# A change to a kernel

A Trainium2 kernel in raw Bass. Each change is traced through the code before it is run; then its result is given, and at the end why.

## The inputs

From the reference program:

~~~python
D_MODEL = 1024
BATCH = 1
SEQ = 256
DEPTH = 2
N_A_LAYERS = DEPTH // 2
N_B_LAYERS = DEPTH - N_A_LAYERS
POOL_WINDOWS = (2, 4, 8, 16)
N_POOL_GROUPS = len(POOL_WINDOWS)
POOL_GROUP = D_MODEL // N_POOL_GROUPS
HEAD_DIM = 64
N_HEADS = D_MODEL // HEAD_DIM
MOBA_BLOCK = 256
MOBA_TOPK = 3
Q_BLOCK = 128
NUM_BUCKETS = 32
MAX_DISTANCE = 128
D_FF = -(-8 * D_MODEL // (3 * 256)) * 256
EPS = 1e-6
N_MIXERS = 4
N_HEADS_GROUP = D_MODEL // (N_MIXERS * HEAD_DIM)
GROUP_WIDTH = N_HEADS_GROUP * HEAD_DIM
MIX_WIDTH = N_MIXERS * GROUP_WIDTH
Q_BLK = 128
GRID_W = 64
NA_ROWS = 8
NA_COLS = 16
DIFF_QK_DIM = HEAD_DIM // 2
DIL_PATTERNS = ((128, 1), (512, 4), (2048, 16))
MLA_Q_RANK = D_MODEL // 4
MLA_KV_RANK = D_MODEL // 8
MLA_NOPE = HEAD_DIM
MLA_ROPE = HEAD_DIM // 2
MLA_V = HEAD_DIM
ROPE_THETA = 10000.0
T5_BUCKETS = 32
T5_MAX_DIST = 1024
T5_HEADS = 2 * N_HEADS_GROUP
D_FF_2 = ((8 * D_MODEL + 3 * 256 - 1) // (3 * 256)) * 256
_drawn_inputs = setup_inputs
def setup_inputs(seed=0):
    out = dict(first_inputs(seed))
    for name, value in second_inputs(seed + 1).items():
        if name != "x":
            out[name + "_2"] = value
    return out
def setup_inputs(seed=0):
    import zlib
    import numpy as np
    out = dict(_drawn_inputs(seed))
    spreads = {}
    factors = {'kv_norm': 2.668, 'na_rpb_2': 4.45, 'mla_q_norm_2': 8.0, 'mla_kv_norm_2': 6.864}
    for name, (base, spread) in spreads.items():
        noise = np.random.default_rng([zlib.crc32(name.encode()), seed]).standard_normal(out[name].shape)
        drawn = base * np.exp(spread * noise) if base else spread * noise
        out[name] = __import__('jax').numpy.asarray(drawn.astype(out[name].dtype))
    for name, factor in factors.items():
        out[name] = (out[name] * factor).astype(out[name].dtype)
    return out
~~~

## The kernel

This version passes the check below. Parts that the changes do not touch are left out, as marked.

~~~python
import math
from contextlib import ExitStack
import numpy as np
import concourse.bass as bass
from concourse import mybir
F32 = mybir.dt.float32
F32R = mybir.dt.float32r
ALU = mybir.AluOpType
ACT = mybir.ActivationFunctionType
AX_X = mybir.AxisListType.X
P = 128
T = 256
D = 1024
TT = T // P
# ... lines 15 to 18 left out
NB = DFF // FB
# ... lines 20 to 32 left out
FFN_U = [1, 50, 98, 146]
MOBA_U = 34
MIX_U = [83, 131]
N_UNITS = 179
# ... lines 37 to 49 left out
def shape_constants():
# ... lines 51 to 76 left out
    first = np.clip(c - 8, 0, 48)[:, None]
    inside = (c[None, :] >= first) & (c[None, :] < first + 16)
# ... lines 79 to 86 left out
def moba_script():
    s = [("q_norm",)]
    def unit(n):
        return [("unit", n), ("split", n + 2), ("proj", n)]
    s += unit(0) + [("kv_norm",)] + unit(1) + [("kv_h",)]
    for n in range(2, 6):
        s += unit(n)
    def S(*x):
        return [("S", i) for i in x] + [("N", i) for i in x]
    def TH(*x):
        return [("T", i) for i in x]
# ... lines 98 to 104 stand in the diff
def mix_script():
    s = []
    def unit(n):
        return [("unit", n), ("split", n + 2), ("proj", n)]
    def S(*x):
        return [("S", i) for i in x]
    def N(*x):
        return [("N", i) for i in x]
    def TH(*x):
        return [("T", i) for i in x]
    def V(*x):
# ... lines 116 to 129 stand in the diff
    with ctx:
        def sb(name, shape, dt=F32):
            return ctx.enter_context(nc.sbuf_tensor(name, shape, dt))
# ... lines 133 to 137 left out
        x = sb("x", [P, TT, D])
        xn = sb("xn", [P, TT, D])
# ... lines 140 to 147 left out
        vg = sb("vg", [P, 2, TT, 4 * HD])
# ... lines 149 to 154 left out
        msq = sb("msq", [P, 8])
        rstd = sb("rstd", [P, 8])
        neghalf = sb("neghalf", [P, 8])
# ... lines 158 to 167 left out
        rope = sb("rope", [P, 2, T])
# ... lines 169 to 183 left out
        def latq(t):
            return xn[:, 0, t * MLA_QR:(t + 1) * MLA_QR]
        def latkv(t):
            return xn[:, 0, 2 * MLA_QR + t * MLA_KVR:2 * MLA_QR + (t + 1) * MLA_KVR]
        latT = xn[:, 1, 0:768].rearrange("p (c t) -> p c t", c=3)
        ropet = pt[:, 2:4, :]
# ... lines 190 to 195 left out
        bank = [ctx.enter_context(nc.psum_tensor(f"bank{i}", [P, HALF], F32)) for i in range(8)]
# ... lines 197 to 200 left out
        hi_ready, lo_ready, units_used = sem("hi_ready"), sem("lo_ready"), sem("units_used")
# ... lines 202 to 210 left out
        x_ready, squares, msq_ready, rstd_ready = sem("x_ready"), sem("squares"), sem("msq_ready"), sem("rstd_ready")
        xn_ready, xT_ready, hT_hi, hT_lo = sem("xn_ready"), sem("xT_ready"), sem("hT_hi"), sem("hT_lo")
        acc_ready = sem("acc_ready")
        silu_ready, glu_ready, act_hi, act_ready = sem("silu_ready"), sem("glu_ready"), sem("act_hi"), sem("act_ready")
        proj_out = sem("proj_out")
# ... lines 216 to 225 left out
        NORM_X = {0: 0, 1: 1, 2: 2, 3: 2, 4: 3, 5: 4, 6: 5, 7: 6, 8: 7, 9: 8, 10: 9}
# ... lines 227 to 229 left out
        GAIN_SRC = {0: a["norm_mixer"][0], 1: a["norm_ffn"][0], 2: a["norm_mixer"][1], 3: a["kv_norm"],
                    4: a["norm_ffn"][1], 5: a["final_norm"], 6: a["attn_norm_2"][0], 7: a["ffn_norm_2"][0],
# ... lines 232 to 237 stand in the diff
        def stage_items(layer):
            return 16 + 20 * layer, 16 + 17 * layer, 12 + 9 * layer
# ... lines 240 to 243 left out
        for l in range(2):
            i0, q0, _ = stage_items(l)
            nt = 0
            for ev in mix_script():
                if ev[0] == "T":
                    first = item_of_head(ev[1])
                    for i in range(first, first + (2 if 8 <= ev[1] < 12 else 1)):
                        freed[i0 + i] = q0 + nt + 1
                if ev[0] in ("T", "diff_T"):
                    nt += 1
        for i in range(8, 56):
            T_BEFORE[i] = freed[i - 8]
        def down_from(tile, start, n):
            ap = tile[:, 0:n]
            return bass.AP(ap.tensor, ap.offset + start, [list(ap.ap[0]), [-1, n]])
        def kr_parts(dst, src):
            d = dst[:, 0:KC * 192].rearrange("p (k n) -> p k n", k=KC)
            s = src[:, 0:KC * 160].rearrange("p (k n) -> p k n", k=KC)
            return [(d[:, :, 0:160], s[:, :, 0:160]), (d[:, :, 160:176], s[:, :, 144:160]),
                    (d[:, :, 176:192], s[:, :, 128:144])]
# ... lines 264 to 292 left out
        def _(sp):
            def load(src, n, b=0, slot=None):
                if not (isinstance(n, int) and n < SLOTS and isinstance(b, int)):
                    sp.wait_ge(lo_ready, n - 2 + 3 * b)
# ... lines 297 to 301 left out
                sp.dma_start(dst, src).then_inc(raw_in[s], 16)
            def load_gain(j):
                if j >= 2:
                    prev = j - 2
                    if prev == 5:
                        sp.wait_ge(x_ready, 4 * 5)
# ... lines 308 to 327 left out
            sp.dma_start(rope[64:128, :, :], c["c_rope"]).then_inc(small_in, 16)
# ... lines 329 to 421 left out
            for t in range(TT):
# ... lines 423 to 427 left out
        def _(pool):
            pool.memset(neghalf[:, :], -0.5).then_inc(consts_set, 1)
            pool.wait_ge(consts_set, 1)
# ... lines 431 to 438 stand in the diff
                    pool.wait_ge(small_in, 16 * 16)
                for q in range(2):
# ... lines 441 to 443 left out
            def mix(l):
                pool.wait_ge(mla_ms, l + 1)
                pool.tensor_tensor(rstd[:, 2:6], msq[:, 2:6], neghalf[:, 0:4], ALU.pow).then_inc(mla_rs, 1)
# ... lines 447 to 454 stand in the diff
            mix(1)
            rsqrt(8)
            rsqrt(9)
        @block.scalar
        def _(act):
            def split(n, b=0):
                s = slot_of(n)
                act.wait_ge(raw_in[s], 16 * (n // SLOTS + 1 + b))
                if not (isinstance(b, int) and n + 3 * b < SLOTS):
                    act.wait_ge(units_used, n - 2 + 3 * b)
                if n in (MIX_U[0] + 1, MIX_U[1] + 1):
                    for dst, src in kr_parts(whi[:, s, :], raw[:, s, :]):
                        i = act.activation(dst, src, ACT.Copy)
                    i.then_inc(hi_ready, 1)
                else:
# ... lines 470 to 481 stand in the diff
                dst = o_hi if j == 2 else h_hi
# ... lines 483 to 493 stand in the diff
            def ffn(f):
                u0, e0 = FFN_U[f], NB * f
                norm([1, 4, 7, 9][f])
# ... lines 497 to 500 left out
                def silu(b, par):
                    act.wait_ge(units_used, u0 + 3 * b)
                    act.wait_ge(glu_ready, e0 + b)
                    act.activation(sil, bank[2 * par][:, :], ACT.Silu).then_inc(silu_ready, 1)
                split(u0 + 2)
                split(u0 + 3)
                act.wait_ge(units_used, u0 + 1)
                if e0:
                    act.wait_ge(glu_ready, e0)
# ... lines 510 to 512 left out
                def block_steps(b, par):
                    for k in (1, 2, 3):
                        split(u0 + k, b)
# ... lines 516 to 518 left out
                    block_steps(b, 0)
                    block_steps(b + 1, 1)
                n = u0 + 3 * (NB - 1)
# ... lines 522 to 530 stand in the diff
            def exps(i, item, biased, width0=T):
                act.wait_ge(maxed, i + 1)
                s = i % 8
                for q in range(2):
                    w = width0 if q == 0 else T
                    src = pr[:, s, q, 0:w] if biased else bank[i % 2][:, q * T:q * T + w]
                    e = act.activation(pr[:, s, q, 0:w], src, ACT.Exp, bias=negmax[:, s, q:q + 1],
# ... lines 538 to 544 left out
            def o_copy(no, nheads, bk, chunk):
                act.wait_ge(pv_done, nheads)
                act.activation(o_hi[:, chunk:chunk + 2, :], bank[bk][:, :].rearrange("p (c k) -> p c k", c=2),
                               ACT.Copy).then_inc(out_hi, 1)
            for t in range(TT):
                for h in range(2):
                    square(0, t, h)
# ... lines 552 to 554 left out
            split(0)
            for k in range(4):
                if k == 1:
                    split(1)
                act.wait_ge(pool_d, k + 1)
                act.activation(h_hi[:, 2 * k:2 * k + 2, :], bank[k][:, :].rearrange("p (c k) -> p c k", c=2),
                               ACT.Copy).then_inc(hT_hi, 1)
            split(2)
            ffn(0)
# ... lines 564 to 570 stand in the diff
                    split(MOBA_U + ev[1])
                elif k == "proj" and ev[1] < 12:
                    n = ev[1]
                    par = ((n - 4) // 2) % 2
                    bk = bank[4 + n % 2]
                    if n < 4:
                        proj_copy(n, MOBA_U + n, qall[:, 2 * n:2 * n + 2, :].rearrange("p a b -> p (a b)"), bk[:, :], HD ** -0.5)
                    elif n % 2 == 0:
                        if n >= 8:
                            act.wait_ge(scores, 4 * ((n - 4) // 2) - 4)
                        proj_copy(n, MOBA_U + n, kg[:, par].rearrange("p a b -> p (a b)"), bk[:, :])
                    else:
                        if n >= 9:
                            act.wait_ge(pv_done, 4 * ((n - 4) // 2) - 4)
                        proj_copy(n, MOBA_U + n, vg[:, par].rearrange("p a b -> p (a b)"), bk[:, :])
                elif k == "S":
# ... lines 587 to 589 left out
                elif k == "O":
# ... lines 591 to 593 left out
            def mix(l):
                i0, q0, p0 = stage_items(l)
                hd0 = 16 + 16 * l
# ... lines 597 to 605 stand in the diff
                    if k == "split":
                        split(u0 + ev[1])
                    elif k == "proj":
                        n = ev[1]
                        bk = bank[(6 if n < 2 else 4) + n % 2]
                        if n == 0:
                            act.wait_ge(units_used, u0 + 1)
                            act.wait_ge(squares, 4 * NORM_X[6 + 2 * l] + 4)
                            for t in range(TT):
                                if l or t:
                                    act.wait_ge(mla_sq, 4 * l + t)
                                act.activation(junk[:, 0:MLA_QR], bk[:, t * T:t * T + MLA_QR], ACT.Square, scale=MLA_QR ** -0.5,
                                               accum_out=msm[:, t:t + 1]).then_inc(mla_sq, 1)
                        elif n == 1:
                            act.wait_ge(units_used, u0 + 2)
                            for t in range(TT):
                                act.wait_ge(mla_sq, 4 * l + 2 + t)
                                act.activation(junk[:, 0:MLA_KVR], bk[:, t * P:t * P + P], ACT.Square, scale=MLA_KVR ** -0.5,
                                               accum_out=msm[:, 2 + t:3 + t]).then_inc(mla_sq, 1)
                        elif n < 11:
# ... lines 626 to 635 left out
                            proj_copy(n, u0 + n, dst, bk[:, :], scale)
                    elif k == "mla_T":
                        act.wait_ge(small_in, 16 * 16)
                        act.wait_ge(mla_t, l + 1)
                        for cc in range(3):
                            src = bank[0][:, cc * T:(cc + 1) * T] if cc < 2 else bank[1][:, 0:T]
# ... lines 642 to 678 left out
        def _(dve):
# ... lines 680 to 684 left out
            def split(n, b=0):
                s = slot_of(n)
                dve.wait_ge(hi_ready, n + 1 + 3 * b)
                if n in (MIX_U[0] + 1, MIX_U[1] + 1):
                    parts = zip(kr_parts(wlo[:, s, :], raw[:, s, :]), kr_parts(whi[:, s, :], raw[:, s, :]))
                    for (dst, src), (hi, _) in parts:
                        i = dve.tensor_tensor(dst, src, hi.bitcast(F32), ALU.subtract)
                    i.then_inc(lo_ready, 1)
                else:
                    dve.tensor_tensor(wlo[:, s, :], raw[:, s, :], whi[:, s, :].bitcast(F32), ALU.subtract).then_inc(lo_ready, 1)
            def add_residual(version, t, h):
                if (t, h) == (1, 1):
                    dve.wait_ge(units_used, LAST_U[version] + 1)
                else:
                    dve.wait_ge(acc_ready, 3 * ACC_NO[version] + 2 * t + h + 1)
                if version == 1 and (t, h) == (0, 0):
                    dve.wait_ge(small_in, 16 * 16)
                xs = x[:, t, h * HALF:(h + 1) * HALF]
                acc = bank[ACC[2 * t + h]][:, :]
                if version == 1:
                    tmp = pr[:, 7, :, :].rearrange("p a b -> p (a b)")
                    if t or h:
                        dve.wait_ge(x_ready, 2 * t + h)
                    then_wait(dve.tensor_tensor(tmp, acc, pt[:, h, :], ALU.mult))
                    dve.tensor_tensor(xs, xs, tmp, ALU.add).then_inc(x_ready, 1)
# ... lines 710 to 723 stand in the diff
                dst = x if j == 5 else xn
                done = x_ready if j == 5 else fin if j == 10 else xn_ready
                dve.scalar_tensor_tensor(out=dst[:, t, cols], in0=x[:, t, cols], scalar=rstd[:, t:t + 1],
                                         in1=gains[:, j % 2, cols], op0=ALU.mult, op1=ALU.mult).then_inc(done, 1)
            def h_lo_out(j, t, h):
                dst, hi = (o_lo, o_hi) if j == 2 else (h_lo, h_hi)
                dve.wait_ge(hT_hi, 4 * HT_NO[j] + 2 * t + h + 1)
                cols = (slice(None), slice(4 * h, 4 * h + 4), slice(t * P, (t + 1) * P))
                dve.tensor_tensor(dst[cols], bank[2 * t + h][:, :].rearrange("p (c k) -> p c k", c=4),
                                  hi[cols].bitcast(F32), ALU.subtract).then_inc(hT_lo, 1)
            def norm(j):
                v = NORM_X[j]
# ... lines 736 to 749 stand in the diff
                dve.wait_ge(small_in, 16 * 16)
                for l in range(2):
                    for r in range(2):
                        dve.tensor_tensor_reduce(lam_in[:, l, 64 * r:64 * r + 32], lam_in[:, l, 64 * r:64 * r + 32],
                                                 lam_in[:, l, 64 * r + 32:64 * r + 64], 1.0, 0.0, ALU.mult, ALU.add,
                                                 lam_s[:, l, r:r + 1]).then_inc(lam_r, 1)
                for l in range(2):
# ... lines 757 to 759 left out
                    dve.tensor_scalar(subln_s[:, l:l + 1], subln[:, l:l + 1], 1.0 - init, None, ALU.mult).then_inc(lam_done, 1)
                dve.wait_ge(lam_done, 2)
            def ffn(f):
                u0, e0 = FFN_U[f], NB * f
                norm([1, 4, 7, 9][f])
                split(u0 + 1)
                if f == 0:
                    lambdas()
                def glu(b, par):
                    dve.wait_ge(silu_ready, e0 + b + 1)
                    if not (isinstance(b, int) and e0 + b == 0):
                        dve.wait_ge(act_ready, e0 + b)
                    dve.wait_ge(units_used, (u0 + 2 if isinstance(b, int) and b == 0 else u0 + 1 + 3 * b))
                    up = ACC[1] if isinstance(b, int) and b == 0 else 2 * par + 1
                    dve.tensor_tensor(act32, sil, bank[up][:, :], ALU.mult).then_inc(glu_ready, 1)
                    dve.wait_ge(glu_ready, e0 + b + 1)
# ... lines 776 to 780 left out
                    dve.wait_ge(act_hi, e0 + b + 1)
                    dve.tensor_tensor(lo, act32, hi.bitcast(F32), ALU.subtract).then_inc(act_ready, 1)
# ... lines 783 to 813 left out
            def normal(i, width0=T, lam=None):
# ... lines 815 to 822 left out
                else:
                    then_wait(dve.tensor_scalar(rsum[:, s, :], rsum[:, s, :], lam, None, ALU.mult))
# ... lines 825 to 848 left out
            for ev in moba_script():
                k = ev[0]
                if k == "q_norm":
                    norm(2)
                    split(MOBA_U + 1)
                elif k == "kv_norm":
                    for t in range(TT):
                        for h in range(2):
                            normalise(3, t, h)
                elif k == "kv_h":
                    for t in range(TT):
                        for h in range(2):
                            h_lo_out(3, t, h)
                elif k == "split" and ev[1] < 17:
                    split(MOBA_U + ev[1])
                elif k == "S":
# ... lines 865 to 868 left out
                elif k == "N":
                    normal(ev[1], P)
                elif k == "O":
                    g = ev[1]
# ... lines 873 to 896 stand in the diff
                i0, q0, p0 = stage_items(l)
                u0 = MIX_U[l]
                if l == 0:
                    final_norm_1()
                else:
                    norm(8)
                split(u0 + 1)
                for ev in mix_script():
                    k = ev[0]
                    if k == "split" and ev[1] < 16:
                        split(u0 + ev[1])
                    elif k == "proj" and ev[1] == 1:
                        dve.wait_ge(mla_sq, 4 * l + 4)
                        dve.tensor_scalar(msq[:, 2:6], msm[:, 0:4], EPS, None, ALU.add).then_inc(mla_ms, 1)
                        dve.wait_ge(mla_rs, l + 1)
                        for t in range(TT):
                            dve.tensor_scalar(latq(t), bank[6][:, t * T:(t + 1) * T], rstd[:, 2 + t:3 + t], None, ALU.mult)
                            e = dve.tensor_scalar(latkv(t), bank[7][:, t * P:(t + 1) * P], rstd[:, 4 + t:5 + t], None, ALU.mult)
                        e.then_inc(mla_lat, 1)
                        for r in range(2):
                            rr = slice(64 + 32 * r, 96 + 32 * r)
                            e = dve.tensor_tensor(ropet[64:96, r, 0:T], bank[7][rr, T:2 * T], rope[rr, 1, :], ALU.mult)
                        e.then_inc(mla_rope, 1)
                        dve.wait_ge(mla_rope, 4 * l + 1)
                        if l:
                            dve.wait_ge(scores, i0 - 16)
                        dve.tensor_tensor(qall[64:96, 4:8, :], ropet[64:96, 0, 0:T].unsqueeze(1).broadcast_to([32, 4, T]),
                                          ropet[64:96, 1, 0:T].unsqueeze(1).broadcast_to([32, 4, T]), ALU.add).then_inc(mla_rope, 1)
                    elif k == "mla_G":
                        dve.wait_ge(mla_g, 3 * l + 1)
                        dve.wait_ge(mla_rope, 4 * l + 2)
                        for c2 in range(2):
                            for r in range(2):
                                rr = slice(64 + 32 * r, 96 + 32 * r)
                                e = dve.tensor_tensor(ropet[64:96, r, :].rearrange("p (c k) -> p c k", c=2),
                                                      bank[c2][rr, :].rearrange("p (c k) -> p c k", c=2),
                                                      rope[rr, 0, :].unsqueeze(1).broadcast_to([32, 2, T]), ALU.mult)
                            then_wait(e)
                            e = dve.tensor_tensor(qall[64:96, 2 * c2:2 * c2 + 2, :],
                                                  ropet[64:96, 0, :].rearrange("p (c k) -> p c k", c=2),
                                                  ropet[64:96, 1, :].rearrange("p (c k) -> p c k", c=2), ALU.add)
                            e.then_inc(mla_rope, 1)
                            dve.wait_ge(mla_rope, 4 * l + 3 + c2)
                    elif k == "S":
# ... lines 941 to 953 left out
                    elif k == "N":
# ... lines 955 to 957 left out
                    elif k == "diff_stats":
# ... lines 959 to 962 left out
                    elif k == "diff_norm":
                        dve.wait_ge(d_rs, l + 1)
                        dve.tensor_tensor(dno.rearrange("p (g n) -> p g n", n=HD), bank[6][:, :].rearrange("p (g n) -> p g n", n=HD),
                                          drs[:, :].unsqueeze(2).broadcast_to([P, 8, HD]), ALU.mult).then_inc(d_n, 1)
                    elif k == "diff_T":
                        q = q0 + T_DIFF
                        dve.wait_ge(pt_ready, q + 1)
                        dve.scalar_tensor_tensor(out=o_lo[:, 2:4, :].rearrange("p a b -> p (a b)"), in0=bank[2 + q % 2][:, :],
                                                 scalar=subln_s[:, l:l + 1],
                                                 in1=o_hi[:, 2:4, :].bitcast(F32).rearrange("p a b -> p (a b)"),
                                                 op0=ALU.mult, op1=ALU.subtract).then_inc(out_lo, 1)
                    elif k == "O":
                        g = ev[1]
                        o_low(OUT_HI[l][g], [6, 7, None, 0][g], MIX_OUT_CHUNK[g])
            mix(0)
# ... lines 978 to 993 stand in the diff
                pe.matmul(dst, ahi, bhi, start=first, stop=False)
                pe.matmul(dst, ahi, blo, start=False, stop=False)
                return pe.matmul(dst, alo, bhi, start=False, stop=last)
# ... lines 997 to 1002 left out
            def feature_major(n, bk, toks, j, src):
                hi, lo = w8(n)
                for kc in range(KC):
                    mm = three(bank[bk][:, j * T + toks.start:j * T + toks.stop],
                               hi[:, kc, j * P:(j + 1) * P], lo[:, kc, j * P:(j + 1) * P],
                               src[0][:, kc, toks], src[1][:, kc, toks], kc == 0, kc == KC - 1)
                return mm
            def first_feature_major(n, bk, src, j):
                hi, lo = w8(n)
                pe.wait_ge(lo_ready, n + 1)
                for kc in range(KC):
                    if kc % 4 == 0:
                        pe.wait_ge(hT_hi, 4 * HT_NO[j] + 3 + kc // 4)
                    for w in (hi, lo):
                        pe.matmul(bank[bk][:, 0:T], w[:, kc, 0:P], src[0][:, kc, :], start=(kc == 0 and w is hi), stop=False)
                wait_h(j, 1)
                for kc in range(KC):
                    pe.matmul(bank[bk][:, 0:T], hi[:, kc, 0:P], src[1][:, kc, :], start=False, stop=(kc == KC - 1))
                return feature_major(n, bk, ALL, 1, src)
            def first_token_major(n, bk, t, j):
                hi, lo = w8(n)
                pe.wait_ge(lo_ready, n + 1)
                dst = bank[bk][:, t * FB:(t + 1) * FB]
# ... lines 1026 to 1034 left out
            def token_major(n, bk, col, width, t, src, wcols, total=FB):
                hi, lo = w8(n, total)
                for kc in range(KC):
# ... lines 1038 to 1046 stand in the diff
                                       src[1][:, chunks + k, t * P:(t + 1) * P], hi[:, k, h * HALF:(h + 1) * HALF],
                                       lo[:, k, h * HALF:(h + 1) * HALF], first and k == 0, last and k == 1)
                        if last and (t, h) != (1, 1):
                            mm.then_inc(acc_ready, 1)
                return mm
            def used(bump):
                bump.then_inc(units_used, 1)
            def transposes(j, t):
                for h in range(2):
                    pe.wait_ge(xn_ready, 4 * XN_NO[j] + 2 * t + h + 1)
                    if HT_NO[j] == 3:
                        pe.wait_ge(hT_lo, 4 * 2 + 2 * t + h + 1)
                    for k in range(4):
                        mm = pe.transpose(bank[2 * t + h][:, k * P:(k + 1) * P],
                                          xn[:, t, (4 * h + k) * P:(4 * h + k + 1) * P], ident[:, :])
                    mm.then_inc(xT_ready, 1)
            H = (h_hi, h_lo)
            O = (o_hi, o_lo)
# ... lines 1065 to 1083 left out
            pe.wait_ge(lo_ready, 1)
# ... lines 1085 to 1097 left out
            def ffn(f):
                u0, e0 = FFN_U[f], NB * f
# ... lines 1100 to 1104 left out
                used(first_feature_major(u0, ACC[0], H, j))
                pe.wait_ge(lo_ready, u0 + 2)
                for jj in range(2):
                    mm = feature_major(u0 + 1, ACC[1], ALL, jj, H)
                used(mm)
                def gate_up(b, par, off):
                    for u in range(2):
                        pe.wait_ge(lo_ready, u0 + 3 * b + u)
                        if off >= 2:
                            pe.wait_ge(glu_ready, e0 + b - 1)
                        for jj in range(2):
                            mm = feature_major(u0 - 1 + u, 2 * par + u, ALL, jj, H)
                        used(mm)
                def down(b, par, k, first=False, last=False):
                    pe.wait_ge(act_ready, e0 + b + 1)
                    pe.wait_ge(lo_ready, k + 1)
                    used_slot = (u0 + 1) if not last else (u0 + 3 * NB - 1)
                    return residual(used_slot, 2 * par, O, first, last)
                gate_up(1, 1, 1)
                used(down(0, 0, u0 + 4, first=True))
                with pe.Fori(2, NB - 1, 2) as b:
                    gate_up(b, 0, 2)
                    used(down(b - 1, 1, u0 + 1 + 3 * b))
                    gate_up(b + 1, 1, 2)
# ... lines 1129 to 1136 stand in the diff
                    pe.wait_ge(exped, i - 1)
                for qt in range(2):
                    w = P if causal and qt == 0 else T
# ... lines 1140 to 1152 left out
            def head_out(head, q, h, bk, v, causal):
# ... lines 1154 to 1157 left out
                pe.matmul(bank[bk][rows, c0:c0 + T], v[:, 0, h * HD:(h + 1) * HD], p[:, 0:T], start=True, stop=False)
                if causal:
                    mm = pe.matmul(bank[bk][rows, c0 + P:c0 + T], v[:, 1, h * HD:(h + 1) * HD], p[:, T:T + P], start=False, stop=True)
                else:
                    mm = pe.matmul(bank[bk][rows, c0:c0 + T], v[:, 1, h * HD:(h + 1) * HD], p[:, T:2 * T], start=False, stop=True)
                mm.then_inc(pv_done, 1)
            for ev in moba_script():
                k = ev[0]
                if k == "q_norm":
                    for t in range(TT):
                        transposes(2, t)
                elif k == "kv_h":
                    for t in range(TT):
                        transposes(3, t)
                elif k == "unit":
                    n = ev[1]
                    u = MOBA_U + n
                    pe.wait_ge(lo_ready, u + 1)
                    if n < 12:
                        if n >= 2:
                            pe.wait_ge(proj_out, n - 1)
                        if n == 4:
                            wait_h(3, 1)
                        for x2 in range(2):
                            if n == 0:
                                mm = first_feature_major(u, 4, O, 2) if x2 == 0 else mm
                            elif n < 4:
                                mm = feature_major(u, 4 + n % 2, ALL, x2, O)
# ... lines 1186 to 1189 left out
                        used(mm)
                    else:
                        if n == 12:
                            pe.wait_ge(proj_out, 12)
                        pe.wait_ge(out_lo, 3 if n == 12 else n - 11)
                        mm = residual(u, 2 * (n - 12), O, n == 12, n == 15)
                        used(mm)
                elif k == "S":
# ... lines 1198 to 1200 left out
                    pe.wait_ge(proj_out, 5 + 2 * g)
# ... lines 1202 to 1205 left out
                elif k == "V":
                    i = ev[1]
                    g = i // 4
                    if i % 4 == 0:
                        pe.wait_ge(proj_out, 6 + 2 * g)
# ... lines 1211 to 1216 left out
            def mix(l):
                i0, q0, p0 = stage_items(l)
# ... lines 1219 to 1225 stand in the diff
                    k = ev[0]
                    if k == "unit":
                        n = ev[1]
                        u = u0 + n
                        bk = (6 if n < 2 else 4) + n % 2
                        if n:
                            pe.wait_ge(lo_ready, u + 1)
                        if 4 <= n < 11:
                            pe.wait_ge(proj_out, p0 + n - 3)
                        if n == 1:
                            for t in range(TT):
                                token_major(u, bk, t * P, P, t, H, slice(0, P), 192)
                            hi, lo = w8(u, 192)
                            for kc in range(KC):
                                mm = three(bank[bk][:, T:2 * T], hi[:, kc, 64:192], lo[:, kc, 64:192],
                                           h_hi[:, kc, :], h_lo[:, kc, :], kc == 0, kc == KC - 1)
                            used(mm)
                        elif n == 0:
                            first_token_major(u, bk, 0, j)
                            transposes(j, 1)
                            used(first_token_major(u, bk, 1, j))
                        elif n < 11 and (n - 2) % 3 == 2:
                            for t in range(TT):
                                mm = token_major(u, bk, t * FB, FB, t, H, slice(0, FB))
                            used(mm)
                        elif n < 11:
                            for x2 in range(2):
                                mm = feature_major(u, bk, ALL, x2, H)
                            used(mm)
                        else:
                            if n == 11:
                                pe.wait_ge(proj_out, p0 + 9)
# ... lines 1258 to 1261 left out
                            mm = residual(u, MIX_OUT_CHUNK[n - 11], O, n == 11, n == 14)
                            used(mm)
                    elif k == "mla_T":
                        pe.wait_ge(mla_lat, l + 1)
                        for cc in range(3):
                            for t in range(TT):
                                dst = bank[0][:, cc * T + t * P:cc * T + (t + 1) * P] if cc < 2 else bank[1][:, t * P:(t + 1) * P]
                                src = latq(t)[:, cc * P:(cc + 1) * P] if cc < 2 else latkv(t)
                                mm = pe.transpose(dst, src, ident[:, :])
                        mm.then_inc(mla_t, 1)
                    elif k == "mla_G":
# ... lines 1273 to 1278 left out
                        mm.then_inc(mla_g, 1)
                        for h in range(4):
                            mm = pe.matmul(bank[2 + h // 2][0:HD, (h % 2) * T:(h % 2 + 1) * T], wukv[:, h, 0, :], latT[:, 2, :],
                                           start=True, stop=True)
                        mm.then_inc(mla_g, 1)
                        for t in range(TT):
                            mm = pe.matmul(bank[6][:, t * T:(t + 1) * T], latT[:, 2, tile(t)], wukv[:, :, 1, :], start=True, stop=True)
                        mm.then_inc(mla_g, 1)
                    elif k == "S":
                        i = ev[1]
# ... lines 1289 to 1293 left out
                        else:
                            g = 0 if i < 8 else 1 if i < 16 else 2
                            pe.wait_ge(proj_out, p0 + 3 * g + 2)
# ... lines 1297 to 1314 left out
                    elif k == "V":
# ... lines 1316 to 1318 left out
                        if h % 4 == 0:
                            if g:
                                pe.wait_ge(proj_out, p0 + 3 * (g - 1) + 3)
# ... lines 1322 to 1374 left out
~~~

## The check

Each version is built for the chip and then run in the instruction-level simulator with its race detector on. The run must end, and the outputs must be finite and agree with the reference within bounds. A version can fail by a data race, a semaphore race, a deadlock, NaN or inf, wrong values, a read of memory that it has not written, or a refusal by the build. The simulator fills memory that was never written with NaN and refuses most reads of bytes that still belong to an earlier tile.

## Change 1, to the kernel above

~~~diff
--- before.py
+++ after.py
@@ -98,7 +98,7 @@
     for g in range(4):
         i = 4 * g
         s += S(i, i + 1) + unit(6 + 2 * g)
-        s += TH(i) + S(i + 2, i + 3) + TH(i + 1) + unit(7 + 2 * g)
+        s += TH(i, i + 1) + S(i + 2, i + 3) + unit(7 + 2 * g)
         s += TH(i + 2, i + 3) + [("V", i + h) for h in range(4)] + [("O", g)]
     s += unit(14) + [("unit", 15), ("split", 17)]
     return s
@@ -116,14 +116,14 @@
         return [("V", i) for i in x]
     s += unit(0) + unit(1) + unit(2) + [("mla_T",)] + unit(3) + [("mla_G",)] + unit(4)
     s += S(0, 1) + N(0, 1) + unit(5)
-    s += TH(0) + S(2, 3) + N(2, 3) + TH(1) + unit(6)
-    s += S(4, 5) + N(4, 5) + TH(2, 3) + V(0, 1, 2, 3) + [("O", 0)] + S(6, 7) + N(6, 7) + unit(7)
-    s += TH(4) + S(8, 9) + N(8, 9) + TH(5) + unit(8)
-    s += S(10, 11) + N(10, 11) + TH(6, 7) + V(4, 5, 6, 7) + [("O", 1)] + S(12, 13) + N(12, 13) + unit(9)
-    s += S(14, 15) + N(14, 15) + TH(8, 9, 10, 11) + V(8, 9, 10, 11) + [("diff_stats",)] + unit(10)
-    s += [("diff_norm",)] + S(16, 17) + N(16, 17) + [("diff_T",)] + unit(11)
-    s += TH(12) + S(18, 19) + N(18, 19) + TH(13) + unit(12)
-    s += TH(14, 15) + V(12, 13, 14, 15) + [("O", 3)] + unit(13) + [("unit", 14), ("split", 16)]
+    s += TH(0, 1) + S(2, 3) + N(2, 3) + unit(6)
+    s += TH(2, 3) + S(4, 5) + N(4, 5) + V(0, 1, 2, 3) + [("O", 0)] + S(6, 7) + N(6, 7) + unit(7)
+    s += TH(4, 5) + S(8, 9) + N(8, 9) + TH(6, 7) + V(4, 5, 6, 7) + [("O", 1)] + S(10, 11) + N(10, 11) + unit(8)
+    s += TH(8, 9) + S(12, 13) + N(12, 13) + V(8, 9) + S(14, 15) + N(14, 15) + unit(9)
+    s += TH(10, 11) + V(10, 11) + [("diff_stats",)] + S(16, 17) + N(16, 17) + [("diff_norm",)] + unit(10)
+    s += [("diff_T",)] + S(18, 19) + N(18, 19) + TH(12) + unit(11)
+    s += TH(13, 14) + V(12, 13) + TH(15) + unit(12)
+    s += V(14, 15) + [("O", 3)] + unit(13) + [("unit", 14), ("split", 16)]
     return s
 def bass_two_stacks(nc, a, c, out):
     ctx = ExitStack()
@@ -232,6 +232,11 @@
                     8: a["attn_norm_2"][1], 9: a["ffn_norm_2"][1], 10: a["final_norm_2"]}
         LAST_U = {1: POOL_U, 2: FFN_U[0] + 32, 3: MOBA_U + 15, 4: FFN_U[1] + 32, 6: MIX_U[0] + 14,
                   7: FFN_U[2] + 32, 8: MIX_U[1] + 14, 9: FFN_U[3] + 32}
+        AFTER_FFN = (2, 4, 7, 9)
+        def tile_no(v, t):
+            return 8 + 2 * t + (v - 4) if v in (4, 5) else 2 * v + t
+        def part_no(v, t, h):
+            return 2 * tile_no(v, t) + h
         OUT_HI = [{0: 4, 1: 5, 3: 6}, {0: 7, 1: 8, 3: 9}]
         OUT_LO = [[4, 5, 6, 7], [8, 9, 10, 11]]
         T_DIFF = 12
@@ -431,8 +436,10 @@
             pool.memset(rpb_pad, 0.0).then_inc(pad_set, 1)
             def rsqrt(version):
                 for t in range(TT):
-                    pool.wait_ge(msq_ready, 2 * version + t + 1)
-                    pool.tensor_tensor(rstd[:, t:t + 1], msq[:, t:t + 1], neghalf[:, 0:1], ALU.pow).then_inc(rstd_ready, 1)
+                    rsqrt_tile(version, t)
+            def rsqrt_tile(version, t):
+                pool.wait_ge(msq_ready, tile_no(version, t) + 1)
+                pool.tensor_tensor(rstd[:, t:t + 1], msq[:, t:t + 1], neghalf[:, 0:1], ALU.pow).then_inc(rstd_ready, 1)
             def mask_na(l):
                 pool.wait_ge(na_in, 256 * (l + 1))
                 if l == 0:
@@ -447,8 +454,11 @@
                 mask_na(l)
                 pool.wait_ge(d_ms, l + 1)
                 pool.tensor_tensor(drs[:, :], dms[:, :], neghalf[:, :], ALU.pow).then_inc(d_rs, 1)
-            for v in range(6):
+            for v in range(4):
                 rsqrt(v)
+            for t in range(TT):
+                for v in (4, 5):
+                    rsqrt_tile(v, t)
             mix(0)
             rsqrt(6)
             rsqrt(7)
@@ -470,12 +480,12 @@
                     act.activation(whi[:, s, :], raw[:, s, :], ACT.Copy).then_inc(hi_ready, 1)
             def square(version, t, h):
                 if version:
-                    act.wait_ge(x_ready, 4 * (version - 1) + 2 * t + h + 1)
-                    act.wait_ge(msq_ready, 2 * version)
+                    act.wait_ge(x_ready, part_no(version, t, h) - 3)
+                    act.wait_ge(msq_ready, tile_no(version - 1, t) + 1)
                 else:
                     act.wait_ge(x_in, 32)
                 if version or t or h:
-                    act.wait_ge(squares, 4 * version + 2 * t + h)
+                    act.wait_ge(squares, part_no(version, t, h))
                 act.activation(junk[:, :], x[:, t, h * HALF:(h + 1) * HALF], ACT.Square, scale=1.0 / 32,
                                accum_out=ssq[:, t, h:h + 1]).then_inc(squares, 1)
             def h_out(j, t, h):
@@ -483,11 +493,13 @@
                 act.wait_ge(xT_ready, 4 * (HT_NO[j] - 1) + 2 * t + h + 1)
                 act.activation(dst[:, 4 * h:4 * h + 4, t * P:(t + 1) * P],
                                bank[2 * t + h][:, :].rearrange("p (c k) -> p c k", c=4), ACT.Copy).then_inc(hT_hi, 1)
-            def norm(j, square_too=True):
+            def norm(j, square_too=True, late_split=None):
                 for t in range(TT):
                     for h in range(2):
                         if square_too:
                             square(NORM_X[j], t, h)
+                    if t == 0 and late_split is not None:
+                        split(late_split)
                 for t in range(TT):
                     for h in range(2):
                         h_out(j, t, h)
@@ -522,9 +534,8 @@
                 split(n + 1)
                 split(n + 2)
                 silu(NB - 1, 0)
-                for k in (3, 4):
-                    if n + k < N_UNITS:
-                        split(n + k)
+                if n + 3 < N_UNITS:
+                    split(n + 3)
             def proj_copy(no, n, dst, bk, scale=1.0):
                 act.wait_ge(units_used, n + 1)
                 act.activation(dst, bk, ACT.Copy, scale=scale).then_inc(proj_out, 1)
@@ -564,7 +575,7 @@
             for ev in moba_script():
                 k = ev[0]
                 if k == "q_norm":
-                    norm(2)
+                    norm(2, late_split=MOBA_U + 1)
                 elif k == "kv_h":
                     norm(3, False)
                 elif k == "split":
@@ -597,9 +608,14 @@
                 u0 = MIX_U[l]
                 if l == 0:
                     for t in range(TT):
-                        for h in range(2):
-                            square(4, t, h)
-                norm(6 + 2 * l)
+                        for v in (4, 5):
+                            for h in range(2):
+                                square(v, t, h)
+                        if t == 0:
+                            split(u0 + 1)
+                    norm(6, square_too=False)
+                else:
+                    norm(8, late_split=u0 + 1)
                 nt = 0
                 for ev in mix_script():
                     k = ev[0]
@@ -710,14 +726,14 @@
                 else:
                     dve.tensor_tensor(xs, xs, acc, ALU.add).then_inc(x_ready, 1)
             def mean_square(version, t):
-                dve.wait_ge(squares, 4 * version + 2 * t + 2)
+                dve.wait_ge(squares, part_no(version, t, 1) + 1)
                 if version:
-                    dve.wait_ge(rstd_ready, 2 * version)
+                    dve.wait_ge(rstd_ready, tile_no(version - 1, t) + 1)
                 dve.tensor_scalar(msq[:, t:t + 1], ssq[:, t, 0:1], ssq[:, t, 1:2], EPS, ALU.add, ALU.add).then_inc(msq_ready, 1)
             def normalise(j, t, h):
                 if (t, h) == (0, 0):
                     dve.wait_ge(gains_in[j % 2], 16 * (j // 2 + 1))
-                dve.wait_ge(rstd_ready, 2 * NORM_X[j] + t + 1)
+                dve.wait_ge(rstd_ready, tile_no(NORM_X[j], t) + 1)
                 if j in XN_NO and XN_NO[j] > 1:
                     dve.wait_ge(xT_ready, 4 * (HT_NO[j] - 2) + 2 * t + 2)
                 cols = slice(h * HALF, (h + 1) * HALF)
@@ -736,14 +752,22 @@
                 add_residual(v, 0, 0)
                 add_residual(v, 0, 1)
                 mean_square(v, 0)
-                add_residual(v, 1, 0)
-                normalise(j, 0, 0)
-                add_residual(v, 1, 1)
-                normalise(j, 0, 1)
+                if v in AFTER_FFN:
+                    normalise(j, 0, 0)
+                    normalise(j, 0, 1)
+                    add_residual(v, 1, 0)
+                    h_lo_out(j, 0, 0)
+                    add_residual(v, 1, 1)
+                    h_lo_out(j, 0, 1)
+                else:
+                    add_residual(v, 1, 0)
+                    normalise(j, 0, 0)
+                    add_residual(v, 1, 1)
+                    normalise(j, 0, 1)
                 mean_square(v, 1)
                 normalise(j, 1, 0)
                 normalise(j, 1, 1)
-                for t in range(TT):
+                for t in range(1 if v in AFTER_FFN else 0, TT):
                     for h in range(2):
                         h_lo_out(j, t, h)
             def lambdas():
@@ -873,24 +897,18 @@
                     o_low(g, 0 if g == 3 else 6 + g % 2, 2 * g)
             ffn(1)
             def final_norm_1():
-                for h in range(2):
-                    add_residual(4, 0, h)
-                mean_square(4, 0)
-                add_residual(4, 1, 0)
-                add_residual(4, 1, 1)
-                normalise(5, 0, 0)
-                normalise(5, 0, 1)
-                mean_square(4, 1)
-                mean_square(5, 0)
-                normalise(5, 1, 0)
-                normalise(5, 1, 1)
-                normalise(6, 0, 0)
-                normalise(6, 0, 1)
-                mean_square(5, 1)
-                for h in range(2):
-                    normalise(6, 1, h)
-                for h in range(2):
-                    h_lo_out(6, 0, h)
+                for t in range(TT):
+                    for h in range(2):
+                        add_residual(4, t, h)
+                    mean_square(4, t)
+                    for h in range(2):
+                        normalise(5, t, h)
+                    mean_square(5, t)
+                    for h in range(2):
+                        normalise(6, t, h)
+                    if t == 0:
+                        for h in range(2):
+                            h_lo_out(6, 0, h)
                 for h in range(2):
                     h_lo_out(6, 1, h)
             def mix(l):
@@ -978,16 +996,12 @@
             ffn(2)
             mix(1)
             ffn(3)
-            add_residual(9, 0, 0)
-            add_residual(9, 0, 1)
-            mean_square(9, 0)
-            add_residual(9, 1, 0)
-            normalise(10, 0, 0)
-            add_residual(9, 1, 1)
-            mean_square(9, 1)
-            normalise(10, 0, 1)
-            for h in range(2):
-                normalise(10, 1, h)
+            for t in range(TT):
+                for h in range(2):
+                    add_residual(9, t, h)
+                mean_square(9, t)
+                for h in range(2):
+                    normalise(10, t, h)
         @block.tensor
         def _(pe):
             def three(dst, ahi, alo, bhi, blo, first, last):
@@ -1038,9 +1052,9 @@
                     mm = three(bank[bk][:, col:col + width], src[0][:, kc, t * P:(t + 1) * P], src[1][:, kc, t * P:(t + 1) * P],
                                hi[:, kc, wcols], lo[:, kc, wcols], kc == 0, kc == KC - 1)
                 return mm
-            def residual(n, chunks, src, first, last):
+            def residual(n, chunks, src, first, last, tiles=range(TT)):
                 hi, lo = w2(n)
-                for t in range(TT):
+                for t in tiles:
                     for h in range(2):
                         for k in range(2):
                             mm = three(bank[ACC[2 * t + h]][:, :], src[0][:, chunks + k, t * P:(t + 1) * P],
@@ -1129,8 +1143,19 @@
                     used(down(b, 0, u0 + 4 + 3 * b))
                 b = NB - 1
                 gate_up(b, 0, 2)
-                used(down(b - 1, 1, u0 + 1 + 3 * b))
-                used(down(b, 0, u0 + 2 + 3 * b, last=True))
+                for t in range(TT):
+                    pe.wait_ge(act_ready, e0 + b + t)
+                    pe.wait_ge(lo_ready, u0 + 2 + 3 * b + t)
+                    mm = residual(u0 + 1 + 3 * b, 2, O, False, False, (t,))
+                    if t:
+                        used(mm)
+                    if t == 0:
+                        pe.wait_ge(act_ready, e0 + b + 1)
+                        pe.wait_ge(lo_ready, u0 + 3 + 3 * b)
+                    elif f in (1, 2):
+                        transposes(6 if f == 1 else 8, 0)
+                    mm = residual(u0 + 2 + 3 * b, 0, O, False, True, (t,))
+                used(mm)
             ffn(0)
             def scores_of(i, q, k, causal):
                 if i >= 2:
@@ -1219,7 +1244,6 @@
                 hd0 = 16 + 16 * l
                 u0 = MIX_U[l]
                 j = 6 + 2 * l
-                transposes(j, 0)
                 nt = 0
                 t_of = {}
                 for ev in mix_script():
~~~

### Trace

1. The hunks, in order.
 - `moba_script`: `TH(i, i + 1)` moves before `S(i + 2, i + 3)`.
 - `mix_script`: T, V, S and the diff steps move between units. The timing of `pr` slots and the pt banks is touched.
 - New `tile_no` and `part_no` renumber `squares`, `msq_ready` and `rstd_ready` for versions 4 and 5; `AFTER_FFN` is new too.
 - Pool: `rsqrt_tile` walks versions 4 and 5 per tile.
 - ACT `square`: new wait values. `norm` gains `late_split`. The ffn tail drops `split(n + 4)`. The moba and mix heads place that split after tile 0's squares.
 - DVE: `mean_square` and `normalise` waits change. `norm` puts `h_lo_out(j, 0, h)` among the tile 1 residuals. `final_norm_1` and the last norm go per tile.
 - PE: `residual` takes `tiles`. The ffn tail goes per tile, with `transposes(6 or 8, 0)` inside. `mix` loses `transposes(j, 0)`.

2. Numbering. `tile_no(v, t)` is 2v+t outside versions 4 and 5. For those it gives (4,0)=8, (5,0)=9, (4,1)=10, (5,1)=11, and (6,0)=12. Pool signals in the order (4,0), (5,0), (4,1), (5,1), which matches. ACT squares come in the same order, and `part_no(4,0,0)`=16 follows `part_no(3,1,1)`=15. The counters agree.

3. Does `part_no(version, t, h) - 3` name the right `x_ready`? For version 2, (0,0) gives 8-3=5, and the former expression gives 4·1+1=5. For (1,1) it gives 11-3=8, and the former gives 4+3+1=8. For version 4, (0,0) gives 13. Versions 1 to 3 supply 12, so 13 is the first residual part. For (5,0,0), 18-3=15 is the first output of `normalise(5, 0, ·)` after parts 13 and 14. These values are right.

4. PE tail for f=0, with u0=1 and NB=11 (D_FF 2816; unit u0+32 is last), b=10. At t=0, `lo_ready` 33 guards unit 32, `act_ready` 10 guards chunks 2, then `act_ready` 11 and `lo_ready` 34 guard unit 33. At t=1 the waits are 11 and 34. `used(mm)` fires once for unit 32 (at t=1) and once for unit 33. Parts (0,0), (0,1) and (1,0) of the last unit each raise `acc_ready`, three in all, which fits `3 * ACC_NO[version]`. No stall arises here.

5. Late split for f=0. `n = u0 + 3 * (NB - 1)` = 31, so the ffn tail ends at `split(34)` and the dropped one is 35 = `MOBA_U + 1`, which `late_split=MOBA_U + 1` restores. Its wait is `units_used` 33, raised by the bump of unit 32 at PE's t=1. For f=0 no transposes stand before that bump, so it arrives. The order of splits stays 34, 35, and DVE's `split(MOBA_U + 1)` after `norm(2)` meets it.

6. First use of the new DVE order: `norm(2)`, with `NORM_X[2]`=2, which is in `AFTER_FFN`. Before it `x_ready` is 4, from version 1. The DVE stream is:
 - `add_residual(2, 0, 0)` → 5, `add_residual(2, 0, 1)` → 6.
 - `mean_square(2, 0)`, `normalise(2, 0, 0)`, `normalise(2, 0, 1)`.
 - `add_residual(2, 1, 0)` → 7.
 - `h_lo_out(2, 0, 0)`, which opens with `dve.wait_ge(hT_hi, 4 * HT_NO[j] + 2 * t + h + 1)`.
 - Only then `add_residual(2, 1, 1)` → 8.

7. What is `HT_NO[2]`? Its definition is left out. The printed PE test `HT_NO[j] == 3` waits `hT_lo, 4 * 2 + ...`, which covers the previous transposed stage, and `h_out` uses `HT_NO[j] - 1` for `xT_ready` because the pool stage has no transposes. The moba stage is the third user of the counter (pool 4, norm 1 4), so the value is 2 and the DVE wait is for 9. The eight earlier increments cannot satisfy it; only the first `h_out(2, 0, 0)` can. In any case `h_lo_out` subtracts `o_hi` data which that same `h_out` writes.

8. Where does ACT issue `h_out(2, 0, 0)`? `norm(2, late_split=35)` runs a complete first loop: `square(2,0,0)`, `square(2,0,1)`, `split(35)`, `square(2,1,0)`, `square(2,1,1)`. Only in the second `for t in range(TT)` does it call `h_out`. `square(2,1,0)` waits `x_ready` 10-3=7, which is met. `square(2,1,1)` waits `x_ready` 8.

9. Can anything else bring `x_ready` to 8? The printed increments of `x_ready` are in `add_residual` and in `normalise(5, ...)`. The eighth is `add_residual(2, 1, 1)`, behind the blocked DVE wait. So DVE holds at `hT_hi` ≥ 9 with `x_ready` = 7, and ACT holds at `x_ready` ≥ 8 with `hT_hi` = 8. Each engine runs its own instruction stream and a blocked wait stops what follows on it; the Trainium skill's overview page says engines meet only through semaphores. The cycle closes. In the former order both residuals of tile 1 preceded every `h_lo_out`, which is why ACT's two loops worked.

10. Do the other heads share it? `final_norm_1` calls `h_lo_out(6, 0, h)` at t=0, before `add_residual(4, 1, h)`. ACT in `mix(0)` does all squares of tile 1 before `norm(6, square_too=False)`. `square(4,1,0)` waits `part_no` 20-3=17, while DVE has supplied 12+2+2=16. The same cycle occurs there. `mix(1)` with `norm(8)` repeats the form of step 6.

11. PE transposes in the tail for f=1: `transposes(6, 0)` waits `xn_ready` of tile 0, which comes before DVE's `h_lo_out`. The late split of 84 waits `units_used` 82, bumped after those transposes. ACT has squared tile 0 for versions 4 and 5 by then, so that chain closes by itself and adds no second cycle.

12. Script reordering: the moved T, V and S events depend on left-out lines for slots and pt banks, so nothing is decided there. They run after the stall: `norm(2)` precedes every moba event on DVE.

13. Forecast: the earliest certain fault is the wait cycle of steps 6 to 9 between DVE and ACT at the entry of the moba stage. It holds on every schedule, because both sides are fixed program order and the missing increments have a single source. Any possible race in the reordered scripts would lie beyond it. The version should stop with engines waiting on each other.

Verdict before the run: it deadlocks (chance of passing: 3 in 100).

### Result

The version deadlocked.

~~~text
DeadlockException: Deadlock detected!
simulate(): machine quiescent with 32 timeline(s) still parked — deadlock:
  core 0 I-153: parked on SemWait { wait: SyncWait { sync_type: semaphore, id: 104, ant_name: Some("lo_ready"), wait_mode: sem_ge_imm, wait_value: Some(36), wait_reg: None }, receive_overhead_ns: 0 }
  core 0 I-1971: parked on SemWait { wait: SyncWait { sync_type: semaphore, id: 130, ant_name: Some("hT_hi"), wait_mode: sem_ge_imm, wait_value: Some(9), wait_reg: None }, receive_overhead_ns: 7 }
  core 0 I-4027: parked on SemWait { wait: SyncWait { sync_type: semaphore, id: 128, ant_name: Some("xn_ready"), wait_mode: sem_ge_imm, wait_value: Some(11), wait_reg: None }, receive_overhead_ns: 29 }
[cut]
~~~

## Trying a fix

Steps 6 to 9 found this: I-1971 parked on `hT_hi` 9 is the DVE side, and I-4027 on `xn_ready` 11 waits for tile 1. ACT's line is cut. ACT must issue tile 0's `h_out` before tile 1's squares, in `mix(0)` too, as step 10 requires.

~~~diff
--- before.py
+++ after.py
@@ -501,5 +501,7 @@
                     if t == 0 and late_split is not None:
                         split(late_split)
-                for t in range(TT):
+                        for h in range(2):
+                            h_out(j, 0, h)
+                for t in range(0 if late_split is None else 1, TT):
                     for h in range(2):
                         h_out(j, t, h)
@@ -614,5 +616,6 @@
                         if t == 0:
                             split(u0 + 1)
-                    norm(6, square_too=False)
+                        for h in range(2):
+                            h_out(6, t, h)
                 else:
                     norm(8, late_split=u0 + 1)
~~~

Tile 0's copies need only tile 0's normalised parts and the PE transposes, so `hT_hi` rises before ACT waits on tile 1, at all three changed heads. The total of `hT_hi` increments is unchanged. The risk is what the stall hid: bank reuse under the earlier `h_lo_out`, which rests on the unprinted `ACC`, and the reordered scripts with their left-out waits. Passing is more likely than not. Chance of passing: 72 in 100.

The patched version failed with a data race.

~~~text
PsumBankConflict: PSUM bank conflict (core 0): DVE READ(bank6) and the earlier PE WRITE(bank6) both use PSUM bank 6, partitions 0-31, and nothing orders them: the earlier instruction is PE instruction #3575 and engine DVE is only synchronized with PE instructions through #3557. Two engines may not access one 2048-byte PSUM bank within the same 32-partition quadrant at the same time, reads included and whether or not their bytes overlap (here partitions 0-127 on PE and 0-127 on DVE): the bank is one single-ported RAM per partition and the hardware does not arbitrate. On trn2 the NEFF runs to completion and NRT reports TRAINIUM_NC_ERROR_TYPE_PSUM_COLLISION (NRT_EXEC_COMPLETED_WITH_ERR, code 1004), a colliding read can return corrupted data and a colliding Activation or DVE write is mostly dropped; measured for every pairing of a PE write, an Activation read or write and a DVE read or write in one block, clean across quadrants and across banks. Order the two with a semaphore wait, or put them on different banks. (neuron-cc's scheduler fences such pairs, in a pass concourse does not run;
~~~

### A second try, on top of the first

The stall is gone, but the first patch fell short: it dropped an ordering that ACT's old loops gave. Before, tile 0's `h_out` followed the squares of tile 1, hence both tile 1 `add_residual` calls. Now `hT_hi` rises earlier. The message gives DVE reading bank 6 against PE write #3575, with DVE synchronised through #3557. In `mix`, unit 0 writes bank 6 in `first_token_major`, while DVE may still read tile 1's accumulators. That pair is likely the reported one, since `ACC` and part of the function are left out: six matmuls for part (1, 1) follow part (1, 0)'s signal, putting #3575 in unit 0. PE must wait for both tile 1 reads: `x_ready` 18 in `mix(0)`, 28 in `mix(1)`. One wait before unit 0 covers both and keeps the early transposes and copies.

~~~diff
--- before.py
+++ after.py
@@ -1269,4 +1269,5 @@
                             used(mm)
                         elif n == 0:
+                            pe.wait_ge(x_ready, part_no(7 if l else 4, 1, 1) - 3)
                             first_token_major(u, bk, 0, j)
                             transposes(j, 1)
~~~

Each `x_ready` increment follows its accumulator read, so the wait orders both tile 1 reads before unit 0's writes. It adds no cycle: those residuals need only the finished `ffn` tail and tile 0's copies, which precede it on PE. The counts are 12+4+2=18 and 24+4=28. The remaining risk is the reordered mix script, whose slot and bank waits are partly left out and may not have been reached yet. Chance of passing: 72 in 100.

The patched version passed the check.

The pass confirms that the wait closes the reported bank 6 conflict; it was not run on a chip. The patch cures it and gives up only unit 0's start before tile 1's residual reads. Bank 6's reader rests on the left-out `ACC`, so one of the two reads may need no wait, and the 28 in `mix(1)` was not tested alone.

- "ACT must issue tile 0's `h_out` before tile 1's squares": in `norm(2)` and `norm(8)`, `h_out(j, 0, 0)` may also stand between `square(v, 1, 0)` and `square(v, 1, 1)`, and `h_out(j, 0, 1)` after both. In `mix(0)` both copies must come first, because `final_norm_1` has both calls of `h_lo_out(6, 0, h)` before `add_residual(4, 1, 0)`.
- "Each `x_ready` increment follows its accumulator read": those of `normalise(5, ...)` read no accumulator.
- "tile 0's copies, which precede it on PE": the copies run on ACT; PE has only the transposes.

## Why change 1 failed

Two rules decide the case. A wait may not stand ahead of work that the partner engine needs before it can signal. Before the change, DVE finished both tile 1 residuals before its first `h_lo_out`, so ACT's loop of all squares could always end. The Trainium skill's architecture overview says each engine has its own instruction stream and they synchronise only through semaphores, so a chip would hang too (not run).

The second fault is an ordering that, after change 1, existed only through a chain. PE's first write to bank 6 in `mix` needed `hT_hi`, which ACT raised after tile 1's squares, and those needed DVE's residual reads. PE's own wait on `hT_hi` there is inferred: it would stand in the left-out lines of `first_token_major`, as the printed one stands in `first_feature_major`. Once the copies moved ahead of the squares, the chain no longer carried that order. The Trainium skill's PSUM page says two engines on one bank and quadrant at once collide and the hardware does not arbitrate, so a wait has to supply the order again, or the two have to go on different banks.

The trace in hindsight. The forecast was right, and steps 6 to 9 decided it. Step 7 inferred the wait of 9 from left-out definitions; the message prints it.

Step 11 is false in "bumped after those transposes". In the tail, `if t: used(mm)` comes before the `elif` with `transposes`, so `units_used` 82 (50 + 31 + 1) is raised first. Its conclusion of no second cycle stands.

Step 10's further cycles follow from the printed code, with `x_ready` 17 wanted and 16 supplied in `final_norm_1`. They were not reached in the failing version.

Step 13 placed a possible later race in the reordered scripts of step 12. The race that then showed likely lies at the head of `mix`, where `transposes(j, 0)` had moved into the tail. The patched version keeps the reordered scripts, and they passed.

To carry over. When a change moves one engine's wait ahead of work that it used to follow, list the partner engine's program order up to the increment, and check that nothing there waits for the work now left behind. When a repair raises a signal earlier, list also what the old, later signal ordered for every engine that waits on it.
